# Two-layer trunk: gated linear attention, convolution, dense and expert feed-forward blocks

A Trainium2 kernel in raw Bass, and a series of changes to it. Each change is traced through the code, then its result is given.

The kernel runs two layers over 256 tokens; each mixes tokens by gated linear attention and a depthwise convolution, then applies a dense feed-forward block or routed experts. The sync engine streams weight units of 2048 values per partition into the ring `raw`. The scalar engine makes the high part `w_hi` of each unit, the vector engine subtracts it to give `w_lo`, and the tensor engine multiplies with both. Each engine has its own instruction stream, and semaphores such as `hi_ready`, `lo_ready`, `unit_used` and `cu_ready` order the streams. In `mixer`, the vector engine interleaves convolution taps from the list `DVE_CONV` with attention decay work and the `lo` calls, and the tensor engine does the remaining taps with diagonal matrices.

## The inputs

The reference program's inputs, by name, type and shape:

~~~text
x: float32 [1, 256, 1024]
ln1_w: float32 [2, 1024]
w_in: float32 [2, 1024, 2576]
w_gate_up: float32 [2, 16, 256]
b_gate: float32 [2, 256]
gla_norm_w: float32 [2, 128]
conv_w: float32 [2, 31, 512]
conv_b: float32 [2, 512]
cn_w: float32 [2, 512]
cn_b: float32 [2, 512]
w_out: float32 [2, 1024, 1024]
ln2_w: float32 [2, 1024]
wd_gate: float32 [1, 1024, 2816]
wd_up: float32 [1, 1024, 2816]
wd_down: float32 [1, 2816, 1024]
w_router: float32 [1, 1024, 8]
we_gate: float32 [1, 8, 1024, 2816]
we_up: float32 [1, 8, 1024, 2816]
we_down: float32 [1, 8, 2816, 1024]
final_norm_w: float32 [1024]
~~~

## The kernel

This version passes the check below. Parts that the changes do not touch are left out, as marked.

~~~python
from contextlib import ExitStack
import concourse.bass as bass
from concourse import mybir
F32 = mybir.dt.float32
F32R = mybir.dt.float32r
I32 = mybir.dt.int32
U8 = mybir.dt.uint8
ALU = mybir.AluOpType
ACT = mybir.ActivationFunctionType
AX = mybir.AxisListType.X
P = 128
UNIT = 2048
RAW = 11
RING = 6
MOE_RING = 3
EPS = 1e-6
NEG = -3.0e38
def trunk(nc, x, ln1_w, w_in, w_gate_up, b_gate, gla_norm_w, conv_w, conv_b, cn_w, cn_b, w_out,
          ln2_w, wd_gate, wd_up, wd_down, w_router, we_gate, we_up, we_down, final_norm_w, out):
    _, T, D = x.shape
    L, _, IN_COLS = w_in.shape
    RANK, KEY = w_gate_up.shape[1:]
    DV = gla_norm_w.shape[1]
    TAPS, CH = conv_w.shape[1:]
    VAL = w_out.shape[1] - CH
    HEADS = VAL // DV
    DK = KEY // HEADS
    FF = wd_gate.shape[2]
    NE = w_router.shape[2]
    TT, KD, CT, KT = T // P, D // P, CH // P, KEY // P
    HALF = D // 2
    assert (T, D, DK, DV, KEY, L) == (256, 1024, 64, P, 256, 2) and FF % 512 == 256 and NE == 8
    OFF_V, OFF_G = 2 * KEY, 2 * KEY + VAL
    OFF_R = OFF_G + VAL
    OFF_CA, OFF_CB = OFF_R + RANK, OFF_R + RANK + CH
    IN_AT = {"Q": 0, "K": KEY, "CA0": OFF_CA, "CB0": OFF_CB, "CA1": OFF_CA + 256, "CB1": OFF_CB + 256,
             "V0": OFF_V, "V1": OFF_V + 256, "G0": OFF_G, "G1": OFF_G + 256}
    LATER = ["CA1", "CB1", "G0", "G1"]
    ORDER = [["V0", "CA0", "CB0", "Q", "K", "V1"] + LATER, ["CA0", "CB0", "V0", "V1", "Q", "K"] + LATER]
    DONE = [ORDER[0], ["CA0", "CB0", "Q", "K", "V0", "V1"] + LATER]
    N_IN, N_OUT = len(IN_AT), w_out.shape[1] // 256
    N_MIX = N_IN + N_OUT
    CHUNKS = FF // 256
    N_FF = 3 * CHUNKS
    BASE = [0, N_MIX + N_FF]
    DENSE0 = N_MIX
    MOE0 = BASE[1] + N_MIX
    def number_of(l, name):
        return BASE[l] + ORDER[l].index(name)
    def used(n):
        for l in range(L):
            if BASE[l] <= n < BASE[l] + N_IN:
                return BASE[l] + DONE[l].index(ORDER[l][n - BASE[l]]) + 1
        return n + 1
    assert N_FF % RAW == 0 and N_FF % MOE_RING == 0
    EC = FF // 512 + 1
# ... lines 57 to 65 left out
    GATE_END = [at["gate", c, 1 if c < EC - 1 else 0] for c in range(EC)]
    UP_END = [at["up", c, 1 if c < EC - 1 else 0] for c in range(EC)]
    TURN = [GATE_END[c + 1] for c in range(EC - 1)] + [at["down", EC - 2, 0]]
    SCATTER = [2, 3, 4, 5]
    PICK, SEL_AT = 10, 7
    LAST_UP = UP_END[EC - 1]
    EXTRA = (2 * T) // (P + 1)
    ITEMS = NE + EXTRA
    DIAGS = 6
    ctx = ExitStack()
    with ctx:
        def sem(name):
            return ctx.enter_context(nc.semaphore(name))
        def on(stack):
            return lambda name, shape, dt=F32: stack.enter_context(nc.sbuf_tensor(name, shape, dt))
# ... lines 81 to 86 left out
        X = sb("X", [P, TT, D])
# ... lines 88 to 94 left out
        NPV = KT + 3 * CT + 1
# ... lines 96 to 132 left out
        PAD = TAPS - 1
# ... lines 134 to 172 left out
        s4.close()
        YB = ctx.enter_context(nc.psum_tensor("YB", [P, 4, 512], F32))
        WBS = ctx.enter_context(nc.psum_tensor("WBS", [P, 4, 512], F32))
        WB = [WBS[:, i, :] for i in range(4)]
        raw_ready = [sem(f"raw_ready{i}") for i in range(RAW)]
        x_ready = [sem(f"x_ready{t}") for t in range(TT)]
        first_lnw_ready = sem("first_lnw_ready")
        rows_ready, lnw_ready = sem("rows_ready"), sem("lnw_ready")
        small_ready = sem("small_ready")
        hi_ready, lo_ready, unit_used = sem("hi_ready"), sem("lo_ready"), sem("unit_used")
        pool_step, consts_ready, turned_rows, params_ready = sem("pool_step"), sem("consts_ready"), sem("turned_rows"), sem("params_ready")
        small_hi, small_lo = sem("small_hi"), sem("small_lo")
        squared, rooted, inverted, normed = sem("squared"), sem("rooted"), sem("inverted"), sem("normed")
        h_turned, t_hi_ready, t_lo_ready = sem("h_turned"), sem("t_hi_ready"), sem("t_lo_ready")
        tile_done = sem("tile_done")
        added = sem("added")
        gr_done, gr_copied, logit_done = (sem(s) for s in ("gr_done", "gr_copied", "logit_done"))
        cgate_ready, cu_ready, pads_ready = (sem(s) for s in ("cgate_ready", "cu_ready", "pads_ready"))
        diag_ready, diag_used = sem("diag_ready"), sem("diag_used")
        conv_step = [sem(f"conv_step{c}") for c in range(CT)]
        gate_abs, gate_exp, gate_ln, gate_min, gate_sub, cum_ready = (sem(s) for s in ("gate_abs", "gate_exp", "gate_ln", "gate_min", "gate_sub", "cum_ready"))
        qk_ready, v_ready = sem("qk_ready"), sem("v_ready")
        dif_ready, decay_ready, qE_ready, kE_ready, level_done, level_read = (sem(s) for s in (
            "dif_ready", "decay_ready", "qE_ready", "kE_ready", "level_done", "level_read"))
        coarse_read = sem("coarse_read")
        o_done, o_squared, o_summed, o_rooted, o_inverted, og_ready, o_gated, o_turned, mix_hi, mix_lo = (sem(s) for s in (
            "o_done", "o_squared", "o_summed", "o_rooted", "o_inverted", "og_ready", "o_gated", "o_turned", "mix_hi", "mix_lo"))
        c_summed, c_centred, c_squared, c_varied, c_rooted, c_inverted, c_scaled, c_silu, c_hi, c_lo = (sem(s) for s in (
            "c_summed", "c_centred", "c_squared", "c_varied", "c_rooted", "c_inverted", "c_scaled", "c_silu", "c_hi", "c_lo"))
        dgate_ready, dact_ready, dT_hi_ready, dT_lo_ready = (sem(s) for s in ("dgate_ready", "dact_ready", "dT_hi_ready", "dT_lo_ready"))
        counts_done, xs_half_ready = sem("counts_done"), sem("xs_half_ready")
        d_turned = sem("d_turned")
        logits_done, route_step, lead_exp, choice_ready, places_done, meta_ready, lead_ready = (sem(s) for s in (
            "logits_done", "route_step", "lead_exp", "choice_ready", "places_done", "meta_ready", "lead_ready"))
        cur_ready, sel_ready, gathered, xs_hi_ready, xs_lo_ready = (sem(s) for s in (
            "cur_ready", "sel_ready", "gathered", "xs_hi_ready", "xs_lo_ready"))
        picked_ready = sem("picked_ready")
        egate_ready, eact_ready, eT_done, eT_hi_ready, eT_lo_ready = (sem(s) for s in (
            "egate_ready", "eact_ready", "eT_done", "eT_hi_ready", "eT_lo_ready"))
        y_zeroed, y_hi_ready, y_lo_ready, scattered, quad_added, selT_done, selT_ready = (sem(s) for s in (
            "y_zeroed", "y_hi_ready", "y_lo_ready", "scattered", "quad_added", "selT_done", "selT_ready"))
        out_stored = sem("out_stored")
        h_stored, rows_ready_at, xg_ready, xg_turned = sem("h_stored"), sem("rows_ready_at"), sem("xg_ready"), sem("xg_turned")
        rows_taken = sem("rows_taken")
        h_rows = nc.dram_tensor("h_rows", [T, D], F32, kind="Internal").ap()
        block = ctx.enter_context(nc.Block())
        LEVELS = [P, 64, 32, 16, 8, 4, 2, 1, 0]
        COARSE, FINE = 3, 6
        COARSE_READS = [2, 4, 8]
        PV_BG, PV_CB, PV_CW, PV_CBB, PV_GN = 0, KT, KT + CT, KT + 2 * CT, KT + 3 * CT
        BY_VECTOR = 19
        EARLY = 18
        DVE_CONV = [(c, w) for w in range(EARLY) for c in (0, 1)]
        for w in range(max(TAPS - EARLY, BY_VECTOR)):
            DVE_CONV += [(c, w + EARLY) for c in (0, 1) if w + EARLY < TAPS] + [(2, w)] * (w < BY_VECTOR)
        PE_CONV = [(3, w) for w in range(TAPS)] + [(2, w) for w in range(BY_VECTOR, TAPS)]
        STEPS = [TAPS, TAPS, BY_VECTOR + 1, 1]
        IN_BANK = {"V0": 0, "V1": 3, "CA0": 1, "CB0": 2, "CA1": 1, "CB1": 2, "G0": 0, "G1": 1}
        TURN_BANKS = [[0, 1, 1, 2], [0, 1, 1, 3]]
        def in_bank(name):
            return YB[:, 2 + "QK".index(name), :] if name in "QK" else WB[IN_BANK[name]]
        def turn_bank(j, q):
            return WB[TURN_BANKS[j == 1][q]]
        def o_banks(k):
            return WBS[:, k:k + 2, :].rearrange("p a c -> p (a c)")
        def slot_use(n):
            return n % RAW, n // RAW + 1
        def hi_slot(n):
            return (n - MOE0) % (RING if n < MOE0 else MOE_RING)
        def hi_before(n):
            return n - (RING if n < MOE0 + MOE_RING else MOE_RING)
        wg_v = we_gate[0].rearrange("e (k p) f -> e p k f", p=P)
        wu_v = we_up[0].rearrange("e (k p) f -> e p k f", p=P)
        wd_v = we_down[0].rearrange("e (k p) n -> e p k n", p=P)
        @block.sync
        def _(sp):
            def small(l):
                sp.dma_start(gr_raw[:, l], w_in[l, :, OFF_R:OFF_R + RANK].rearrange("(k p) c -> p k c", p=P)).then_inc(small_ready, 16)
                sp.dma_start(tap_rows[0:TAPS * CT, l, :], conv_w[l].rearrange("w (c p) -> (w c) p", p=P)).then_inc(rows_ready, 16)
                for src, at0, k in ((b_gate, PV_BG, KT), (conv_b, PV_CB, CT), (cn_w, PV_CW, CT), (cn_b, PV_CBB, CT), (gla_norm_w, PV_GN, 1)):
                    r = l * NPV + at0
                    sp.dma_start(pv_rows[r:r + k, :], src[l].rearrange("(c p) -> c p", p=P)).then_inc(rows_ready, 16)
            for t in range(TT):
                sp.dma_start(X[:, t, :], x[0, P * t:P * (t + 1), :]).then_inc(x_ready[t], 16)
                if t == 0:
                    sp.dma_start(lnw[:], ln1_w[0].partition_broadcast(P)).then_inc(first_lnw_ready, 16)
            def load(n, src, k):
                slot, _ = slot_use(n)
                if n >= RAW:
                    sp.wait_ge(unit_used, used(n - RAW))
                sp.dma_start(raw[slot][:].rearrange("p (k c) -> p k c", k=k), src).then_inc(raw_ready[slot], 16)
            def load_mixer(l):
                for j, name in enumerate(ORDER[l]):
                    c0 = IN_AT[name]
                    load(BASE[l] + j, w_in[l, :, c0:c0 + 256].rearrange("(k p) c -> p k c", p=P), 8)
                    if l == 0 and j == 0:
                        for layer in range(L):
                            small(layer)
                        sp.dma_start(wgu[:], w_gate_up.rearrange("l r c -> r l c")).then_inc(small_ready, 16)
                        sp.dma_start(rt_raw[:], w_router[0].rearrange("(k p) e -> p k e", p=P)).then_inc(small_ready, 16)
                for i, j in enumerate([0, 1, 2, 3]):
                    load(BASE[l] + N_IN + i, w_out[l, 256 * j:256 * (j + 1), :].rearrange("(k p) n -> p k n", p=P), 2)
            load_mixer(0)
# ... lines 276 to 314 left out
        def _(pool):
            steps = [0]
            def step(ins):
                steps[0] += 1
                ins.then_inc(pool_step, 1)
                pool.wait_ge(pool_step, steps[0])
# ... lines 321 to 342 left out
            for l in range(L):
                if l:
                    pool.wait_ge(added, 2 * TT)
                pool.memset(cu[:, :, 0:PAD], 0.0).then_inc(pads_ready, 1)
                pool.memset(att[:], 0.0).then_inc(pads_ready, 1)
                for n in range(len(LEVELS) - 1):
                    pool.wait_ge(decay_ready, 8 * l + n + 1)
# ... lines 350 to 376 left out
                pool.indirect_dma_start(xg[:], None, h_rows[:, :], bass.IndirectOffsetOnAxis(rows_at[:, 0:1], 0)).then_inc(xg_ready, 16)
        @block.scalar
        def _(act):
            def hi(n, item=None):
                slot, use = slot_use(n)
                if item is None:
                    act.wait_ge(raw_ready[slot], 16 * use)
                    if hi_before(n) >= 0:
                        act.wait_ge(unit_used, used(hi_before(n)))
                else:
                    act.wait_ge(raw_ready[slot], item * (16 * N_FF // RAW) + 16 * use)
                    act.wait_ge(unit_used, item * N_FF + (n - MOE_RING + 1))
                act.activation(w_hi[:, hi_slot(n), :], raw[slot][:], ACT.Copy).then_inc(hi_ready, 1)
            preloads = []
            def preload(func):
                act.activation(idle[:, len(preloads):len(preloads) + 1], eps[:], func)
                preloads.append(func)
            def square(j, t):
                act.activation(h[:, t, :], X[:, t, :], ACT.Square, accum_out=ss[:, t:t + 1]).then_inc(squared, 1)
                act.wait_ge(squared, TT * j + t + 1)
                act.activation(rstd[:, t:t + 1], ss[:, t:t + 1], ACT.Sqrt, scale=1.0 / D, bias=eps[:]).then_inc(rooted, 1)
            def turned(j, t):
                for g in range(2):
                    q = 2 * t + g
                    act.wait_ge(h_turned, 4 * j + q + 1)
                    act.activation(t_hi[:, 4 * g:4 * g + 4, P * t:P * (t + 1)], turn_bank(j, q).rearrange("p (k t) -> p k t", k=4),
                                   ACT.Copy).then_inc(t_hi_ready, 1)
            def seam(j):
                preload(ACT.Sqrt)
                for t in range(TT):
                    act.wait_ge(added, TT * (j - 1) + t + 1)
                    square(j, t)
                    turned(j, t)
            def after_unit(n):
                act.wait_ge(unit_used, used(n))
            def mixer(l):
                b = BASE[l]
                def decays(n):
                    Dif = Difs[:, n % 2]
                    act.wait_ge(dif_ready, 8 * l + n + 1)
                    if n == 0:
                        act.activation(Dif[:, :, 0:P], Dif[:, :, 0:P], ACT.Exp, scale=1.0 / 16.0)
                        act.activation(Dif[:, :, P:T], cum[:, :, P:T], ACT.Exp, scale=1.0 / 16.0).then_inc(decay_ready, 1)
                    else:
                        act.activation(Dif, Dif, ACT.Exp, scale=1.0 / 16.0).then_inc(decay_ready, 1)
                def v_half(g):
                    after_unit(number_of(l, f"V{g}"))
                    act.activation(v[:, :, 256 * g:256 * (g + 1)], in_bank(f"V{g}").rearrange("p (t c) -> p t c", t=TT),
                                   ACT.Copy).then_inc(v_ready, 1)
                def coarse(n):
                    act.wait_ge(level_done, 9 * l + n + 1)
                    s = LEVELS[n]
                    for r in range(2):
                        bank = YB[:, 2 * (n % 2) + r, :]
                        if n == 0:
                            act.activation(attx[:, r].rearrange("p a i -> p (a i)"), bank[:, 0:2 * P], ACT.Copy).then_inc(coarse_read, 1)
                            continue
                        for p0 in range(0, P, 2 * s):
                            act.activation(att[p0:p0 + s, r, :, p0 + s:p0 + 2 * s],
                                           bank.rearrange("p (a i) -> p a i", i=P)[p0:p0 + s, :, p0 + s:p0 + 2 * s],
                                           ACT.Copy).then_inc(coarse_read, 1)
                def conv_gate(g):
                    after_unit(number_of(l, f"CB{g}"))
                    if g or l:
                        act.wait_ge(cu_ready, 2 * l + g)
                    if g == 0 and l:
                        act.wait_ge(c_silu, CT * l)
                    act.activation(cgate, in_bank(f"CB{g}").rearrange("p (c t) -> p c t", c=2),
                                   ACT.Sigmoid).then_inc(cgate_ready, 1)
                made = [0]
                def diagonals(count):
                    for c, w in PE_CONV[made[0]:made[0] + count]:
                        m = len(PE_CONV) * l + made[0]
                        if m >= DIAGS:
                            act.wait_ge(diag_used, m - DIAGS + 1)
                        act.activation(diag[:, made[0] % DIAGS, :], ident[:], ACT.Copy, scale=taps[:, l, w, c:c + 1]).then_inc(diag_ready, 1)
                        made[0] += 1
                hi(b + 4)
                hi(b + 5)
                preload(ACT.Exp)
                if l == 0:
                    act.wait_ge(params_ready, 1)
                act.wait_ge(logit_done, l + 1)
                for k in range(KT):
                    act.activation(Difs[:, 0, k, :], YB[:, 1, T * k:T * (k + 1)], ACT.Abs,
                                   bias=pv[:, l, PV_BG + k:PV_BG + k + 1]).then_inc(gate_abs, 1)
                act.wait_ge(gate_abs, KT * (l + 1))
                act.activation(Difs[:, 0], Difs[:, 0], ACT.Exp, scale=-1.0).then_inc(gate_exp, 1)
                act.wait_ge(gate_exp, l + 1)
                act.activation(Difs[:, 0], Difs[:, 0], ACT.Ln, bias=1.0).then_inc(gate_ln, 1)
                hi(b + 6)
                preload(ACT.Sigmoid)
                conv_gate(0)
                preload(ACT.Exp)
                decays(0)
                decays(1)
                hi(b + 7)
                diagonals(DIAGS)
                after_unit(number_of(l, "Q"))
                act.activation(qk[:, 0].rearrange("p k t -> p (k t)"), in_bank("Q"), ACT.Copy, scale=DK ** -0.5).then_inc(qk_ready, 1)
                after_unit(number_of(l, "K"))
                act.activation(qk[:, 1].rearrange("p k t -> p (k t)"), in_bank("K"), ACT.Copy).then_inc(qk_ready, 1)
                act.wait_ge(pads_ready, 2 * (l + 1))
                v_half(0)
                decays(2)
                hi(b + 8)
                v_half(1)
                coarse(0)
                hi(b + 9)
                decays(3)
                coarse(1)
                hi(b + 10)
                decays(4)
                preload(ACT.Sigmoid)
                conv_gate(1)
                preload(ACT.Exp)
                coarse(2)
                hi(b + 11)
                decays(5)
                hi(b + 12)
                decays(6)
                hi(b + 13)
                diagonals(3)
                decays(7)
                diagonals(6)
                preload(ACT.Silu)
                act.wait_ge(level_done, 9 * l + 7)
                for g in range(2):
                    after_unit(number_of(l, f"G{g}"))
                    act.activation(og[:, 512 * g:512 * (g + 1)], in_bank(f"G{g}"), ACT.Silu).then_inc(og_ready, 1)
                diagonals(13)
                act.wait_ge(o_done, l + 1)
                act.activation(o_sq, o_banks(0), ACT.Square).then_inc(o_squared, 1)
                preload(ACT.Sqrt)
                diagonals(4)
                act.wait_ge(o_summed, l + 1)
                act.activation(o_ss[:], o_ss[:], ACT.Sqrt, scale=1.0 / DV, bias=eps[:]).then_inc(o_rooted, 1)
                diagonals(len(PE_CONV))
                act.wait_ge(o_turned, l + 1)
                act.activation(t_hi[:, 0:HEADS, :].rearrange("p h t -> p (h t)"), o_banks(0), ACT.Copy,
                               scale=pv[:, l, PV_GN:PV_GN + 1]).then_inc(mix_hi, 1)
                act.wait_ge(diag_used, len(PE_CONV) * (l + 1))
                act.activation(acc[:, 3, :], WB[3][:, 0:T], ACT.Identity, bias=pv[:, l, PV_CB + 3:PV_CB + 4]).then_inc(conv_step[3], 1)
                hi(b + N_MIX)
                act.wait_ge(c_centred, l + 1)
                act.activation(c_sq, acc[:].rearrange("p c t -> p (c t)"), ACT.Square).then_inc(c_squared, 1)
                act.wait_ge(c_varied, l + 1)
                act.activation(c_rms, WB[2][:, T:2 * T], ACT.Sqrt, scale=1.0 / CH, bias=eps[:]).then_inc(c_rooted, 1)
                preload(ACT.Silu)
                for j in range(2):
                    act.wait_ge(c_scaled, 2 * l + j + 1)
                    for c in (2 * j, 2 * j + 1):
                        act.activation(c_sq.rearrange("p (c t) -> p c t", c=CT)[:, c, :], acc[:, c, :], ACT.Silu,
                                       scale=pv[:, l, PV_CW + c:PV_CW + c + 1], bias=pv[:, l, PV_CBB + c:PV_CBB + c + 1]).then_inc(c_silu, 1)
                    act.wait_ge(c_silu, CT * l + 2 * (j + 1))
                    act.activation(t_hi[:, HEADS + 2 * j:HEADS + 2 * j + 2, :], c_sq.rearrange("p (c t) -> p c t", c=CT)[:, 2 * j:2 * j + 2, :],
                                   ACT.Copy).then_inc(c_hi, 1)
                hi(b + N_MIX + 1)
            act.wait_ge(pool_step, 3)
            preload(ACT.Sqrt)
            act.wait_ge(x_ready[0], 16)
            square(0, 0)
            turned(0, 0)
            act.wait_ge(x_ready[1], 16)
            square(0, 1)
            hi(0)
            turned(0, 1)
            act.wait_ge(small_ready, 16 * (L + 2))
            for l in range(L):
                act.activation(gr_hi[:, l], gr_raw[:, l], ACT.Copy).then_inc(small_hi, 1)
            act.activation(rt[:, :, 0:NE], rt_raw[:], ACT.Copy).then_inc(small_hi, 1)
            hi(1)
            hi(2)
            hi(3)
            mixer(0)
            d0 = DENSE0
            seam(1)
            hi(d0 + 2)
            def dense_gate(c, n):
                after_unit(n)
                if c:
                    act.wait_ge(dact_ready, c)
                act.activation(dg[:], WB[c % 2][:], ACT.Silu).then_inc(dgate_ready, 1)
# ... lines 560 to 594 left out
            def xs_half(g, count):
                act.wait_ge(xg_turned, count)
                act.activation(xs_hi[:, 4 * g:4 * g + 4, :], WB[2 * g].rearrange("p (k j) -> p k j", k=4), ACT.Copy).then_inc(
                    [xs_half_ready, xs_hi_ready][g], 1)
            def y_part():
                act.activation(y_hi, YB[:, 0:2, :].rearrange("p a c -> p (a c)"), ACT.Copy, scale=slot_gate[:]).then_inc(y_hi_ready, 1)
# ... lines 601 to 633 left out
        def _(dve):
            def lo(n, item=None):
                slot, _ = slot_use(n)
                if item is None:
                    dve.wait_ge(hi_ready, n + 1)
                else:
                    dve.wait_ge(hi_ready, item * N_FF + (n + 1))
                dve.tensor_tensor(w_lo[slot][:], raw[slot][:], w_hi[:, hi_slot(n), :].bitcast(F32), ALU.subtract).then_inc(lo_ready, 1)
# ... lines 642 to 657 left out
            def residual(t):
                dve.tensor_tensor(X[:, t, :], X[:, t, :], YB[:, 2 * t:2 * t + 2, :].rearrange("p a c -> p (a c)"),
                                  ALU.add).then_inc(added, 1)
# ... lines 661 to 669 left out
            def after_unit(n):
                dve.wait_ge(unit_used, used(n))
            def mixer(l):
                b = BASE[l]
                def conv_input(g):
                    dve.wait_ge(cgate_ready, 2 * l + g + 1)
                    dve.wait_ge(pads_ready, 2 * (l + 1))
                    dve.tensor_tensor(cu[:, 2 * g:2 * g + 2, PAD:], cgate, in_bank(f"CA{g}").rearrange("p (c t) -> p c t", c=2),
                                      ALU.mult).then_inc(cu_ready, 1)
                done = [0]
                def conv(count):
                    for c, w in DVE_CONV[done[0]:done[0] + count]:
                        if w == 0:
                            dve.wait_ge(cu_ready, 2 * l + c // 2 + 1)
                            dve.tensor_scalar(acc[:, c, :], cu[:, c, 0:T], taps[:, l, 0, c:c + 1],
                                              pv[:, l, PV_CB + c:PV_CB + c + 1], ALU.mult, ALU.add).then_inc(conv_step[c], 1)
                        else:
                            dve.wait_ge(conv_step[c], STEPS[c] * l + w)
                            dve.scalar_tensor_tensor(out=acc[:, c, :], in0=cu[:, c, w:w + T], scalar=taps[:, l, w, c:c + 1],
                                                     in1=acc[:, c, :], op0=ALU.mult, op1=ALU.add).then_inc(conv_step[c], 1)
                    done[0] += count
                def differences(n):
                    s = LEVELS[n]
                    Dif = Difs[:, n % 2]
                    if n == 0:
                        dve.wait_ge(cum_ready, l + 1)
                    if n >= 2:
                        dve.wait_ge(kE_ready, 8 * l + n - 1)
                        dve.wait_ge(qE_ready, 8 * l + n - 1)
                    if s == P:
                        dve.tensor_tensor(Dif[:, :, 0:P], cum[:, :, P - 1:P].broadcast_to([P, KT, P]), cum[:, :, 0:P],
                                          ALU.subtract).then_inc(dif_ready, 1)
                        return
                    nb = KT * T // (2 * s)
                    blocks = cum[:].rearrange("p k (b s) -> p (k b) s", s=2 * s)
                    dst = Dif.rearrange("p k (b s) -> p (k b) s", s=2 * s)
                    ref = blocks[:, :, s - 1:s].broadcast_to([P, nb, s])
                    dve.tensor_tensor(dst[:, :, 0:s], ref, blocks[:, :, 0:s], ALU.subtract)
                    dve.tensor_tensor(dst[:, :, s:], blocks[:, :, s:], ref, ALU.subtract).then_inc(dif_ready, 1)
                def q_decayed(n):
                    dve.wait_ge(decay_ready, 8 * l + n + 1)
                    if n == 0:
                        dve.wait_ge(qk_ready, 2 * (l + 1))
                    if n >= 2:
                        dve.wait_ge(level_done, 9 * l + n - 1)
                    dve.tensor_tensor(qkE[n % 2][:, 0], qk[:, 0], Difs[:, n % 2], ALU.mult).then_inc(qE_ready, 1)
                def level_read_out(n):
                    dve.wait_ge(level_done, 9 * l + n + 1)
                    if n == COARSE:
                        dve.wait_ge(coarse_read, COARSE_READS[-1] * (l + 1))
                    else:
                        dve.wait_ge(level_read, 2 * (FINE * l + n - COARSE))
                    for r in range(2):
                        bank = YB[:, 2 * (n % 2) + r, :]
                        ins = dve.copy_predicated(att[:, r], masks[:, n - 1:n, :].broadcast_to([P, 2 * TT, P]),
                                                  bank.rearrange("p (a i) -> p a i", i=P))
                        ins.then_inc(level_read, 1)
                if l:
                    lo(b + 4)
                dve.wait_ge(gr_done, l + 1)
                dve.tensor_copy(gr_t, YB[0:RANK, 0, 0:T]).then_inc(gr_copied, 1)
                if l == 0:
                    dve.wait_ge(turned_rows, L + 1)
                    dve.tensor_copy(taps[:].rearrange("p l w c -> p (l w c)"), YB[:, 2, 0:L * TAPS * CT])
                    dve.tensor_copy(pv[:].rearrange("p l c -> p (l c)"),
                                    YB[:, 2, L * TAPS * CT:L * (TAPS * CT + NPV)]).then_inc(params_ready, 1)
                    lo(b + 2)
                    lo(b + 3)
                    lo(b + 4)
                lo(b + 5)
                dve.wait_ge(logit_done, l + 1)
                dve.wait_ge(gate_abs, KT * (l + 1))
                for k in range(KT):
                    ins = dve.tensor_scalar(cum[:, k, :], YB[:, 1, T * k:T * (k + 1)], pv[:, l, PV_BG + k:PV_BG + k + 1], 0.0,
                                            ALU.add, ALU.min)
                ins.then_inc(gate_min, 1)
                dve.wait_ge(gate_ln, l + 1)
                dve.wait_ge(gate_min, l + 1)
                dve.tensor_tensor(cum[:], cum[:], Difs[:, 0], ALU.subtract).then_inc(gate_sub, 1)
                dve.wait_ge(gate_sub, l + 1)
                if l == 0:
                    dve.wait_ge(pool_step, 4)
                for k in range(KT):
                    for t in range(TT):
                        c = cum[:, k, P * t:P * (t + 1)]
                        ins = dve.tensor_tensor_scan(c, ones[:], c, 0.0, ALU.mult, ALU.add)
                ins.then_inc(cum_ready, 1)
                differences(0)
                differences(1)
                lo(b + 6)
                conv_input(0)
                conv(6)
                lo(b + 7)
                conv(12)
                q_decayed(0)
                q_decayed(1)
                conv(4)
                differences(2)
                lo(b + 8)
                conv(4)
                differences(3)
                lo(b + 9)
                q_decayed(2)
                conv(6)
                lo(b + 10)
                q_decayed(3)
                differences(4)
                conv(4)
                conv_input(1)
                lo(b + 11)
                q_decayed(4)
                differences(5)
                conv(3)
                level_read_out(3)
                q_decayed(5)
                differences(6)
                conv(3)
                level_read_out(4)
                lo(b + 12)
                q_decayed(6)
                differences(7)
                conv(3)
                level_read_out(5)
                q_decayed(7)
                conv(4)
                level_read_out(6)
                conv(3)
                level_read_out(7)
                conv(3)
                level_read_out(8)
                lo(b + 13)
                conv(10)
                dve.wait_ge(o_squared, l + 1)
                dve.tensor_reduce(o_ss[:], o_sq.rearrange("p (a c) -> p a c", c=DV), AX, ALU.add).then_inc(o_summed, 1)
                conv(4)
                dve.wait_ge(o_rooted, l + 1)
                dve.reciprocal(o_ss[:], o_ss[:]).then_inc(o_inverted, 1)
                dve.wait_ge(o_inverted, l + 1)
                dve.wait_ge(og_ready, 2 * (l + 1))
                for t in range(TT):
                    for hd in range(HEADS):
                        a = HEADS * t + hd
                        gate = og.rearrange("p (g t c) -> p g t c", g=2, t=TT)[:, hd // 2, t, DV * (hd % 2):DV * (hd % 2 + 1)]
                        ins = dve.scalar_tensor_tensor(out=o_sq[:, DV * a:DV * (a + 1)], in0=WB[t][:, DV * hd:DV * (hd + 1)],
                                                       scalar=o_ss[:, a:a + 1], in1=gate, op0=ALU.mult, op1=ALU.mult)
                ins.then_inc(o_gated, 1)
                conv(6)
                dve.wait_ge(mix_hi, l + 1)
                dve.scalar_tensor_tensor(out=t_lo[:, 0:HEADS, :].rearrange("p h t -> p (h t)"),
                                         in0=o_banks(0), scalar=pv[:, l, PV_GN:PV_GN + 1],
                                         in1=t_hi[:, 0:HEADS, :].rearrange("p h t -> p (h t)").bitcast(F32),
                                         op0=ALU.mult, op1=ALU.subtract).then_inc(mix_lo, 1)
                conv(len(DVE_CONV))
                dve.wait_ge(conv_step[3], l + 1)
                dve.wait_ge(conv_step[2], (BY_VECTOR + 1) * l + BY_VECTOR)
                dve.tensor_tensor(acc[:, 2, :], acc[:, 2, :], WB[3][:, T:2 * T], ALU.add).then_inc(conv_step[2], 1)
                lo(b + N_MIX)
                dve.wait_ge(c_summed, l + 1)
                dve.scalar_tensor_tensor(out=acc[:], in0=WB[2][:, 0:T].unsqueeze(1).broadcast_to([P, CT, T]), scalar=-1.0 / CH,
                                         in1=acc[:], op0=ALU.mult, op1=ALU.add).then_inc(c_centred, 1)
                dve.wait_ge(c_rooted, l + 1)
                dve.reciprocal(c_rms, c_rms).then_inc(c_inverted, 1)
                dve.wait_ge(c_inverted, l + 1)
                for j in range(2):
                    dve.tensor_tensor(acc[:, 2 * j:2 * j + 2, :], acc[:, 2 * j:2 * j + 2, :], c_rms.unsqueeze(1).broadcast_to([P, 2, T]),
                                      ALU.mult).then_inc(c_scaled, 1)
                for j in range(2):
                    chans = slice(HEADS + 2 * j, HEADS + 2 * j + 2)
                    dve.wait_ge(c_hi, 2 * l + j + 1)
                    dve.tensor_tensor(t_lo[:, chans, :], c_sq.rearrange("p (c t) -> p c t", c=CT)[:, 2 * j:2 * j + 2, :],
                                      t_hi[:, chans, :].bitcast(F32), ALU.subtract).then_inc(c_lo, 1)
                lo(b + N_MIX + 1)
            normalize(0, 0)
            turned(0, 0)
            normalize(0, 1)
            lo(0)
            turned(0, 1)
            dve.wait_ge(small_hi, 3)
            for l in range(L):
                dve.tensor_tensor(gr_lo[:, l], gr_raw[:, l], gr_hi[:, l].bitcast(F32), ALU.subtract).then_inc(small_lo, 1)
            dve.tensor_tensor(rt[:, :, NE:], rt_raw[:], rt[:, :, 0:NE].bitcast(F32), ALU.subtract).then_inc(small_lo, 1)
            lo(1)
# ... lines 852 to 855 left out
            def dense_act(c, n):
                after_unit(n)
                dve.wait_ge(dgate_ready, c + 1)
                if c:
                    dve.wait_ge(dT_lo_ready, c)
                dve.tensor_tensor(dact[:], dg[:], WB[2 + c % 2][:], ALU.mult).then_inc(dact_ready, 1)
            def dense_turn(c):
                dve.wait_ge(dT_hi_ready, c + 1)
                dve.tensor_tensor(dT_lo[:, c % 2].rearrange("p f t -> p (f t)"), YB[:, 0, :] if c == 0 else dact[:],
                                  dT_hi[:, c % 2].rearrange("p f t -> p (f t)").bitcast(F32), ALU.subtract).then_inc(dT_lo_ready, 1)
# ... lines 866 to 884 left out
            def step(ins):
                steps[0] += 1
                ins.then_inc(route_step, 1)
                dve.wait_ge(route_step, steps[0])
# ... lines 889 to 893 left out
            def each(col):
                return col.broadcast_to(list(wide))
# ... lines 896 to 903 left out
            def largest(values, k, onehot):
                step(dve.tensor_reduce(top[:, :, k], values, AX, ALU.max))
                step(dve.tensor_tensor(eq, values, each(top[:, :, k:k + 1]), ALU.is_equal))
                step(dve.tensor_tensor(score, eq, prefer, ALU.mult))
                step(dve.tensor_reduce(top[:, :, 2 + k], score, AX, ALU.max))
                step(dve.tensor_tensor(onehot, score, each(top[:, :, 2 + k:3 + k]), ALU.is_equal))
# ... lines 910 to 932 left out
            def take_picked(bank):
                dve.tensor_copy(picked[:], bank[:, 0:2]).then_inc(picked_ready, 1)
            def turn_rows(count):
                dve.wait_ge(picked_ready, count)
                dve.tensor_scalar(selT[:], token_row[:], picked[:, 0:1], None, ALU.is_equal)
                dve.tensor_copy(slot_gate[:], picked[:, 1:2]).then_inc(selT_ready, 1)
# ... lines 939 to 968 left out
            def y_part(count):
                dve.wait_ge(y_hi_ready, count)
                dve.scalar_tensor_tensor(out=y_lo, in0=YB[:, 0:2, :].rearrange("p a c -> p (a c)"), scalar=slot_gate[:],
                                         in1=y_hi.bitcast(F32), op0=ALU.mult, op1=ALU.subtract).then_inc(y_lo_ready, 1)
# ... lines 973 to 979 left out
            def add_quad(r, count, bank):
                t, half = divmod(r, 2)
                dve.wait_ge(scattered, count)
                dve.wait_ge(quad_added, count)
                dst = X[:, t, HALF * half:HALF * (half + 1)]
                dve.tensor_tensor(dst, dst, bank, ALU.add).then_inc(quad_added, 1)
# ... lines 986 to 1034 left out
        def _(pe):
# ... lines 1036 to 1075 left out
            def tokens_unit(n, bank):
                for t in range(TT):
                    tokens_half(n, bank, t)
# ... lines 1079 to 1124 left out
            def turned(j, q):
                pe.wait_ge(t_hi_ready, 4 * j + q + 1)
                pe.wait_ge(t_lo_ready, 4 * j + q + 1)
            def mixer(l):
                b = BASE[l]
                def gate_logits():
                    pe.wait_ge(gr_copied, l + 1)
                    for k in range(KT):
                        ins = pe.matmul(YB[:, 1, T * k:T * (k + 1)], wgu[:, l, P * k:P * (k + 1)], gr_t, start=True, stop=True)
                    ins.then_inc(logit_done, 1)
                def channels(name, **more):
                    channels_unit(number_of(l, name), in_bank(name), **more)
                def tokens(name):
                    tokens_unit(number_of(l, name), in_bank(name))
                def tokens_tile(name, t, j=None):
                    tokens_half(number_of(l, name), in_bank(name), t, j)
                done = [0]
                def conv(count):
                    for c, w in PE_CONV[done[0]:done[0] + count]:
                        m = len(PE_CONV) * l + done[0]
                        bank = WB[3][:, 0:T] if c == 3 else WB[3][:, T:2 * T]
                        pe.wait_ge(diag_ready, m + 1)
                        pe.matmul(bank, diag[:, done[0] % DIAGS, :], cu[:, c, w:w + T], start=(w in (0, BY_VECTOR) and (c == 3) == (w == 0)),
                                  stop=(w == TAPS - 1)).then_inc(diag_used, 1)
                        done[0] += 1
# ... lines 1150 to 1209 left out
                pe.wait_ge(v_ready, 2 * (l + 1))
                conv(4)
                level(5)
                conv(4)
                level(6)
                conv(4)
                level(7)
                conv(4)
                level(8)
                conv(6)
                pe.wait_ge(coarse_read, COARSE_READS[-1] * (l + 1))
                pe.wait_ge(level_read, 2 * FINE * (l + 1))
# ... lines 1222 to 1228 left out
                ins.then_inc(o_done, 1)
                conv(16)
                pe.wait_ge(o_gated, l + 1)
                for hd in range(HEADS):
# ... lines 1233 to 1236 left out
                ins.then_inc(o_turned, 1)
                conv(len(PE_CONV))
                pe.wait_ge(mix_hi, l + 1)
                pe.wait_ge(mix_lo, l + 1)
# ... lines 1241 to 1319 left out
            def pick(bank):
                for t in range(TT):
                    ins = pe.matmul(bank[:, 0:2], sel[:, t, :], mark[:, t, :], start=(t == 0), stop=(t == TT - 1))
                ins.then_inc(selT_done, 1)
# ... lines 1324 to 1388 left out
_INS = ['x', 'ln1_w', 'w_in', 'w_gate_up', 'b_gate', 'gla_norm_w', 'conv_w', 'conv_b', 'cn_w', 'cn_b', 'w_out',
        'ln2_w', 'wd_gate', 'wd_up', 'wd_down', 'w_router', 'we_gate', 'we_up', 'we_down', 'final_norm_w']
def kernel(**inputs):
# ... lines 1392 to 1396 left out
    for name in _INS:
        a = np.ascontiguousarray(inputs[name])
        arrays[f"in_{name}"] = a
        args.append(nc.dram_tensor(f"in_{name}", a.shape, mybir.dt.from_np(a.dtype), kind="ExternalInput").ap())
    out = nc.dram_tensor("out", inputs["x"].shape, F32, kind="ExternalOutput").ap()
# ... lines 1402 to 1405 left out
~~~

## The check

Each version is built for the chip and then run in the instruction-level simulator with its race detector on. The run must end, and the outputs must be finite and agree with the reference within bounds. A version can fail by a data race (a PSUM bank conflict among them), a semaphore race, a deadlock, NaN or inf, wrong values, a read of memory that it has not written, or a refusal by the build. The simulator fills memory that was never written with NaN and refuses most reads of bytes that still belong to an earlier tile.

## Change 1, to the kernel above

~~~diff
--- before.py
+++ after.py
@@ -221,7 +221,7 @@
         COARSE_READS = [2, 4, 8]
         PV_BG, PV_CB, PV_CW, PV_CBB, PV_GN = 0, KT, KT + CT, KT + 2 * CT, KT + 3 * CT
         BY_VECTOR = 19
-        EARLY = 18
+        EARLY = 15
         DVE_CONV = [(c, w) for w in range(EARLY) for c in (0, 1)]
         for w in range(max(TAPS - EARLY, BY_VECTOR)):
             DVE_CONV += [(c, w + EARLY) for c in (0, 1) if w + EARLY < TAPS] + [(2, w)] * (w < BY_VECTOR)
@@ -504,7 +504,7 @@
                 for g in range(2):
                     after_unit(number_of(l, f"G{g}"))
                     act.activation(og[:, 512 * g:512 * (g + 1)], in_bank(f"G{g}"), ACT.Silu).then_inc(og_ready, 1)
-                diagonals(13)
+                diagonals(10)
                 act.wait_ge(o_done, l + 1)
                 act.activation(o_sq, o_banks(0), ACT.Square).then_inc(o_squared, 1)
                 preload(ACT.Sqrt)
@@ -760,17 +760,17 @@
                 conv_input(0)
                 conv(6)
                 lo(b + 7)
-                conv(12)
+                conv(10)
                 q_decayed(0)
                 q_decayed(1)
-                conv(4)
+                conv(2)
                 differences(2)
                 lo(b + 8)
                 conv(4)
                 differences(3)
                 lo(b + 9)
                 q_decayed(2)
-                conv(6)
+                conv(4)
                 lo(b + 10)
                 q_decayed(3)
                 differences(4)
@@ -779,16 +779,17 @@
                 lo(b + 11)
                 q_decayed(4)
                 differences(5)
-                conv(3)
+                conv(5)
                 level_read_out(3)
+                lo(b + 12)
                 q_decayed(5)
                 differences(6)
-                conv(3)
+                conv(4)
                 level_read_out(4)
-                lo(b + 12)
+                lo(b + 13)
                 q_decayed(6)
                 differences(7)
-                conv(3)
+                conv(5)
                 level_read_out(5)
                 q_decayed(7)
                 conv(4)
@@ -797,7 +798,6 @@
                 level_read_out(7)
                 conv(3)
                 level_read_out(8)
-                lo(b + 13)
                 conv(10)
                 dve.wait_ge(o_squared, l + 1)
                 dve.tensor_reduce(o_ss[:], o_sq.rearrange("p (a c) -> p a c", c=DV), AX, ALU.add).then_inc(o_summed, 1)
~~~

The change lowers `EARLY` to 15, adjusts several `conv(...)` counts, shortens `diagonals(13)` to `diagonals(10)`, and moves `lo(b + 12)` and `lo(b + 13)` earlier. Two things are to be checked: whether tap `(2, 0)` is issued only after `conv_input(1)`, and whether the scalar engine can reach `hi(b + 12)` and `hi(b + 13)` without vector work queued behind the moved `lo` calls.

Before `conv_input(1)` the vector stream issues 6 + 10 + 2 + 4 + 4 + 4 = 30 taps, and with `EARLY = 15` the first 30 entries of `DVE_CONV` belong to channels 0 and 1. `(2, 0)` is entry 32, the third tap of the `conv(5)` after `differences(5)`. Its wait for `cu_ready` at 2 * l + 2 is thus fed by `conv_input(1)`, which is ahead of it.

`lo(b + 12)` waits for `hi(b + 12)`, which follows `decays(5)`; that needs `differences(5)`, ahead of `lo(b + 12)`. `hi(b + 13)` follows `decays(6)`, which needs `differences(6)`, ahead of `lo(b + 13)`.

The two `hi` calls also wait for `used(b + 6)` and `used(b + 7)`, which are b + 7 and b + 8 for `CA1` and `CB1`. `conv_gate(1)`, earlier in the scalar stream, has already waited for b + 8. The loads of the two units wait for `used(b + 1)` and `used(b + 2)`, at most b + 5. The scalar engine needs no vector work from behind either `lo` call, so both are released. `diagonals(10)` brings the diagonals made ahead of the `o_done` wait to 6 + 3 + 6 + 10 = 25, and the `conv` calls printed ahead of `ins.then_inc(o_done, 1)` use 4 + 4 + 4 + 4 + 6 = 22.

Verdict: it passes the check.

Result: the version passed the check.

## Change 2, on top of change 1

~~~diff
--- before.py
+++ after.py
@@ -779,17 +779,16 @@
                 lo(b + 11)
                 q_decayed(4)
                 differences(5)
-                conv(5)
+                conv(3)
                 level_read_out(3)
-                lo(b + 12)
                 q_decayed(5)
                 differences(6)
-                conv(4)
+                conv(3)
                 level_read_out(4)
-                lo(b + 13)
+                lo(b + 12)
                 q_decayed(6)
                 differences(7)
-                conv(5)
+                conv(3)
                 level_read_out(5)
                 q_decayed(7)
                 conv(4)
@@ -798,6 +797,7 @@
                 level_read_out(7)
                 conv(3)
                 level_read_out(8)
+                lo(b + 13)
                 conv(10)
                 dve.wait_ge(o_squared, l + 1)
                 dve.tensor_reduce(o_ss[:], o_sq.rearrange("p (a c) -> p a c", c=DV), AX, ALU.add).then_inc(o_summed, 1)
~~~

The change lowers three `conv(...)` counts after `conv_input(1)` and moves `lo(b + 12)` and `lo(b + 13)` later, the second to just after `level_read_out(8)`. Two things are to be checked: whether no tensor-engine work that the vector engine awaits before the moved `lo` calls needs their `lo_ready` increments, and whether `conv(len(DVE_CONV))` still issues every remaining tap before `acc` is summed.

Units b + 12 and b + 13 are loaded with i = 2 and 3 from `w_out[l, 256 * j:256 * (j + 1), :]`, rows 512 to 1023. These rows multiply the convolution channels, whose parts of `t_hi` and `t_lo` appear only at `c_hi` and `c_lo`. `used` gives n + 1 for them, after all ten input units, and those need `lo` calls only up to `lo(b + 9)`. Ahead of the moved calls the vector engine awaits `level_done` for levels 3 to 8, which work on queries and keys and not on `w_out`. `level(8)` stands ahead of `pe.wait_ge(mix_lo, l + 1)`, and `mix_lo` is raised after both `lo` calls. No awaited level needs the two increments.

`conv(len(DVE_CONV))` slices from `done[0]` past the end of the list, so it issues every tap left, whatever the lowered counts add up to. Each later tap waits for `conv_step[c]` at `STEPS[c] * l + w`. Channel 2 makes 19 increments, which `(BY_VECTOR + 1) * l + BY_VECTOR` awaits before the bank is added, and that addition makes the twentieth, matching `STEPS[2]`.

Verdict: it passes the check.

Result: the version passed the check.

## Change 3, on top of change 2

~~~diff
--- before.py
+++ after.py
@@ -797,7 +797,6 @@
                 level_read_out(7)
                 conv(3)
                 level_read_out(8)
-                lo(b + 13)
                 conv(10)
                 dve.wait_ge(o_squared, l + 1)
                 dve.tensor_reduce(o_ss[:], o_sq.rearrange("p (a c) -> p a c", c=DV), AX, ALU.add).then_inc(o_summed, 1)
~~~

The change deletes the `lo(b + 13)` call that stands between `level_read_out(8)` and `conv(10)` in the vector engine's `mixer`. Two things are to be checked: whether `w_lo` in the slot of unit `b + 13` holds that unit's remainder when the tensor engine reads it, and whether `lo_ready` advances once per unit, as the waits on it count.

`lo(n)` writes `w_lo[slot]`, and for unit 13 of layer 0 the slot is 13 % 11 = 2. With the line gone the vector stream goes from `lo(b + 12)` to `lo(b + N_MIX)`, unit 14, whose slot is 3. Eleven `raw` slots of 8 KiB and six of `w_hi` take 136 KiB per partition. Eleven separate four-byte `w_lo` slots would make 224, above the roughly 208 usable by the Trainium skill's SBUF page. `w_lo[2]` therefore shares the bytes of `raw[2]`. The load of unit 13 filled them with weights, `hi(b + 13)` only read them, and the remainder is never formed.

`lo_ready` stands at 13 after `lo(b + 12)`. `lo(b + N_MIX)` stands behind waits for the attention output and for the convolution, which the tensor engine finishes before its `mix_hi` wait, and it needs `hi(b + N_MIX)`, which waits for earlier units; none of these needs unit 13. It raises the count to 14, the count for unit 13.

The tensor engine is thus released by the wrong unit and reads `w_lo[2]` while the bytes still belong to `raw[2]`. The simulator refuses the read; a chip would multiply by unsplit weights.

Verdict: it reads memory that it has not written, or goes out of bounds.

Result: the version read memory that it had not written, or went out of bounds.

~~~text
RuntimeError: Attempt to read data for sbuf tensor w_lo2 (id: 19) accessed memory that's potentially conflicting with
  - raw2 (line 80, 
~~~
